# Third attention: starting the first score steps during the value projection, and deferring the last query rotation on VectorE

A Trainium2 kernel in raw Bass, reviewed for correctness before it was run.

## The reference

~~~python
import jax, jax.numpy as jnp
from jax import lax
import numpy as np
D_MODEL = 1024
BATCH = 1
SEQ = 512
DEPTH = 2
CHUNK = 64
Q_BLOCK = 128
HEAD_DIM = 64
A_HEADS = D_MODEL // HEAD_DIM
A_KV_HEADS = 4
IDX_HEADS = 8
IDX_DIM = 64
TOPK_MAX = 256
B_HEADS = D_MODEL // HEAD_DIM
D_FF = 4 * D_MODEL
ROPE_THETA = 10000.0
EPS = 1e-6
N_A = DEPTH // 2
N_B = DEPTH - N_A
A_Q = A_HEADS * HEAD_DIM
A_KV = A_KV_HEADS * HEAD_DIM
A_QI = IDX_HEADS * IDX_DIM
A_IN = A_Q + 2 * A_KV + A_QI + IDX_DIM + IDX_HEADS
A_SPLITS = [A_Q, A_Q + A_KV, A_Q + 2 * A_KV, A_Q + 2 * A_KV + A_QI, A_Q + 2 * A_KV + A_QI + IDX_DIM]
B_QK = B_HEADS * HEAD_DIM
B_KV_IN = 2 * B_QK + B_HEADS
def rms_norm(x, g):
    x32 = x.astype(jnp.float32)
    y = x32 * lax.rsqrt(jnp.mean(x32 * x32, axis=-1, keepdims=True) + EPS)
    return (y * g.astype(jnp.float32)).astype(x.dtype)
def apply_rope(x):
    s, d = x.shape[1], x.shape[-1]
    half = d // 2
    inv = 1.0 / (ROPE_THETA ** (jnp.arange(0, d, 2, dtype=jnp.float32) / d))
    ang = jnp.arange(s, dtype=jnp.float32)[:, None] * inv[None, :]
    c = jnp.cos(ang)[None, :, None, :]
    sn = jnp.sin(ang)[None, :, None, :]
    x1 = x[..., :half].astype(jnp.float32)
    x2 = x[..., half:].astype(jnp.float32)
    return jnp.concatenate([x1 * c - x2 * sn, x1 * sn + x2 * c], axis=-1).astype(x.dtype)
def to_blocks(a):
    b, s = a.shape[:2]
    return jnp.moveaxis(a.reshape(b, s // Q_BLOCK, Q_BLOCK, *a.shape[2:]), 1, 0)
def from_blocks(a):
    a = jnp.moveaxis(a, 0, 1)
    return a.reshape(a.shape[0], a.shape[1] * a.shape[2], *a.shape[3:])
def dsa_attention(xn, w_in, w_o):
    b, s, _ = xn.shape
    q, k, v, qi, ki, wi = jnp.split(xn @ w_in, A_SPLITS, axis=-1)
    q = apply_rope(q.reshape(b, s, A_HEADS, HEAD_DIM))
    k = apply_rope(k.reshape(b, s, A_KV_HEADS, HEAD_DIM))
    v = v.reshape(b, s, A_KV_HEADS, HEAD_DIM)
    qi = apply_rope(qi.reshape(b, s, IDX_HEADS, IDX_DIM))
    ki = apply_rope(ki[:, :, None, :])[:, :, 0]
    wi = wi * (IDX_HEADS ** -0.5 * IDX_DIM ** -0.5)
    n_sel = min(TOPK_MAX, s // 4)
    key_pos = jnp.arange(s)
    t_pos = key_pos.reshape(s // Q_BLOCK, Q_BLOCK)
    group = A_HEADS // A_KV_HEADS
    scale = HEAD_DIM ** -0.5
    def block(args):
        qb, qib, wib, tb = args
        limit = (tb // CHUNK + 1) * CHUNK
        admissible = key_pos[None, :] < limit[:, None]
        idx_logits = jnp.einsum('bqhd,bsd->bqhs', qib, ki).astype(jnp.float32)
        score = jnp.einsum('bqhs,bqh->bqs', jax.nn.relu(idx_logits), wib.astype(jnp.float32))
        score = jnp.where(admissible[None], score, -jnp.inf)
        _, sel = lax.top_k(score, n_sel)
        valid = sel < limit[None, :, None]
        k_sel = jax.vmap(lambda kk, ii: kk[ii])(k, sel)
        v_sel = jax.vmap(lambda vv, ii: vv[ii])(v, sel)
        qg = qb.reshape(b, Q_BLOCK, A_KV_HEADS, group, HEAD_DIM)
        logits = jnp.einsum('bqngd,bqknd->bqngk', qg, k_sel).astype(jnp.float32) * scale
        logits = jnp.where(valid[:, :, None, None, :], logits, -jnp.inf)
        p = jax.nn.softmax(logits, axis=-1).astype(v.dtype)
        o = jnp.einsum('bqngk,bqknd->bqngd', p, v_sel)
        return o.reshape(b, Q_BLOCK, A_Q)
    o = lax.map(block, (to_blocks(q), to_blocks(qi), to_blocks(wi), t_pos))
    return from_blocks(o) @ w_o
def shared_kv(h, g_kv, w_kv, b_f):
    b, s, _ = h.shape
    k, v, f_logit = jnp.split(rms_norm(h, g_kv) @ w_kv, [B_QK, 2 * B_QK], axis=-1)
    log_f = jax.nn.log_sigmoid((f_logit + b_f).astype(jnp.float32))
    cum = jnp.moveaxis(jnp.cumsum(log_f, axis=1), 2, 1)
    return (k.reshape(b, s, B_HEADS, HEAD_DIM), v.reshape(b, s, B_HEADS, HEAD_DIM), cum)
def fox_attention(xn, w_q, w_o, k, v, cum):
    b, s, _ = xn.shape
    q = (xn @ w_q).reshape(b, s, B_HEADS, HEAD_DIM)
    key_pos = jnp.arange(s)
    t_pos = key_pos.reshape(s // Q_BLOCK, Q_BLOCK)
    cum_q = to_blocks(jnp.moveaxis(cum, 1, 2))
    scale = HEAD_DIM ** -0.5
    def block(args):
        qb, cqb, tb = args
        logits = jnp.einsum('bqhd,bshd->bhqs', qb, k).astype(jnp.float32) * scale
        decay = jnp.moveaxis(cqb, 1, 2)[..., None] - cum[:, :, None, :]
        causal = key_pos[None, :] <= tb[:, None]
        logits = jnp.where(causal[None, None], logits + decay, -jnp.inf)
        p = jax.nn.softmax(logits, axis=-1).astype(v.dtype)
        o = jnp.einsum('bhqs,bshd->bqhd', p, v)
        return o.reshape(b, Q_BLOCK, B_QK)
    o = lax.map(block, (to_blocks(q), cum_q, t_pos))
    return from_blocks(o) @ w_o
def sq_relu_mlp(xn, w_up, w_down):
    return jnp.square(jax.nn.relu(xn @ w_up)) @ w_down
def first_inputs(seed: int = 0) -> dict:
    key = jax.random.key(seed)
    ks = jax.random.split(key, 16)
    f32 = jnp.float32
    def w(k, shape, fan_in):
        return jax.random.normal(k, shape, f32) * (fan_in ** -0.5)
    def gain(k, shape):
        return 1.0 + 0.01 * jax.random.normal(k, shape, f32)
    return {
        "x": jax.random.normal(ks[0], (BATCH, SEQ, D_MODEL), f32),
        "g_attn_a": gain(ks[1], (N_A, D_MODEL)),
        "w_in_a": w(ks[2], (N_A, D_MODEL, A_IN), D_MODEL),
        "w_o_a": w(ks[3], (N_A, A_Q, D_MODEL), A_Q),
        "g_kv": gain(ks[4], (D_MODEL,)),
        "w_kv_b": w(ks[5], (D_MODEL, B_KV_IN), D_MODEL),
        "b_f": jax.random.uniform(ks[6], (B_HEADS,), f32, minval=1.0, maxval=5.0),
        "g_attn_b": gain(ks[7], (N_B, D_MODEL)),
        "w_q_b": w(ks[8], (N_B, D_MODEL, B_QK), D_MODEL),
        "w_o_b": w(ks[9], (N_B, B_QK, D_MODEL), B_QK),
        "g_mlp": gain(ks[10], (DEPTH, D_MODEL)),
        "w_up": w(ks[11], (DEPTH, D_MODEL, D_FF), D_MODEL),
        "w_down": w(ks[12], (DEPTH, D_FF, D_MODEL), D_FF),
        "g_final": gain(ks[13], (D_MODEL,)),
    }
def first_block(x, g_attn_a, w_in_a, w_o_a, g_kv, w_kv_b, b_f, g_attn_b, w_q_b, w_o_b,
              g_mlp, w_up, w_down, g_final):
    h = x
    k_sh = v_sh = cum_sh = None
    for layer in range(DEPTH):
        if layer < N_A:
            h = h + dsa_attention(rms_norm(h, g_attn_a[layer]), w_in_a[layer], w_o_a[layer])
        else:
            if layer == N_A:
                k_sh, v_sh, cum_sh = shared_kv(h, g_kv, w_kv_b, b_f)
            j = layer - N_A
            h = h + fox_attention(rms_norm(h, g_attn_b[j]), w_q_b[j], w_o_b[j], k_sh, v_sh, cum_sh)
        h = h + sq_relu_mlp(rms_norm(h, g_mlp[layer]), w_up[layer], w_down[layer])
    return rms_norm(h, g_final)
N_MIXERS = 2
N_ATTN_LAYERS = (DEPTH + N_MIXERS - 1) // N_MIXERS
N_GMLP_LAYERS = DEPTH // N_MIXERS
N_HEADS = D_MODEL // HEAD_DIM
N_KV_HEADS = N_HEADS // 4
KV_GROUP = N_HEADS // N_KV_HEADS
Q_WIDTH = N_HEADS * HEAD_DIM
KV_WIDTH = N_KV_HEADS * HEAD_DIM
QKV_WIDTH = Q_WIDTH + 2 * KV_WIDTH
ROPE_PAIRS_AXIS = HEAD_DIM // 4
GRID_W = 64
GMLP_FFN = 6 * D_MODEL
GMLP_HALF = GMLP_FFN // 2
GMLP_CHUNK = 128
GMLP_GROUPS = 16
GMLP_GROUP_WIDTH = GMLP_HALF // GMLP_GROUPS
MLP_HIDDEN = 4 * D_MODEL
N_MOD = 6
def rmsnorm(x, g):
    xf = x.astype(jnp.float32)
    y = xf * lax.rsqrt(jnp.mean(xf * xf, axis=-1, keepdims=True) + EPS)
    return (y * g).astype(x.dtype)
def layernorm(x, g, b):
    xf = x.astype(jnp.float32)
    mu = jnp.mean(xf, axis=-1, keepdims=True)
    xc = xf - mu
    y = xc * lax.rsqrt(jnp.mean(xc * xc, axis=-1, keepdims=True) + EPS)
    return (y * g + b).astype(x.dtype)
def modulate(h, shift, scale):
    return h * (1.0 + scale[:, None, :]) + shift[:, None, :]
def axial_rope_tables(seq_len):
    t = jnp.arange(seq_len, dtype=jnp.int32)
    rows = seq_len // GRID_W
    row = (t // GRID_W - rows // 2).astype(jnp.float32)
    col = (t % GRID_W - GRID_W // 2).astype(jnp.float32)
    inv_freq = ROPE_THETA ** (-jnp.arange(ROPE_PAIRS_AXIS, dtype=jnp.float32) / ROPE_PAIRS_AXIS)
    ang = jnp.concatenate([row[:, None] * inv_freq, col[:, None] * inv_freq], axis=-1)
    return jnp.cos(ang), jnp.sin(ang)
def apply_rope_2(x, cos, sin):
    xp = x.astype(jnp.float32).reshape(*x.shape[:-1], HEAD_DIM // 2, 2)
    x1, x2 = xp[..., 0], xp[..., 1]
    c, s = cos[:, None, :], sin[:, None, :]
    out = jnp.stack([x1 * c - x2 * s, x1 * s + x2 * c], axis=-1)
    return out.reshape(x.shape).astype(x.dtype)
def gqa_attention(h, w_qkv, q_g, k_g, w_o, cos, sin):
    B, T, _ = h.shape
    qkv = h @ w_qkv
    q, k, v = jnp.split(qkv, [Q_WIDTH, Q_WIDTH + KV_WIDTH], axis=-1)
    q = apply_rope_2(rmsnorm(q.reshape(B, T, N_HEADS, HEAD_DIM), q_g), cos, sin)
    k = apply_rope_2(rmsnorm(k.reshape(B, T, N_KV_HEADS, HEAD_DIM), k_g), cos, sin)
    v = v.reshape(B, T, N_KV_HEADS, HEAD_DIM)
    n_blocks = T // Q_BLOCK
    qb = q.reshape(B, n_blocks, Q_BLOCK, N_KV_HEADS, KV_GROUP, HEAD_DIM).transpose(1, 0, 2, 3, 4, 5)
    scale = HEAD_DIM ** -0.5
    def one_block(q_blk):
        s = jnp.einsum('bqkgd,bskd->bkgqs', q_blk, k).astype(jnp.float32) * scale
        p = jax.nn.softmax(s, axis=-1).astype(v.dtype)
        return jnp.einsum('bkgqs,bskd->bqkgd', p, v)
    o = lax.map(one_block, qb)
    o = o.transpose(1, 0, 2, 3, 4, 5).reshape(B, T, Q_WIDTH)
    return o @ w_o
def chunked_gmlp(h, w_in, b_in, ln_g, ln_b, w_s, b_s, w_out):
    B, T, _ = h.shape
    z = jax.nn.gelu(h @ w_in + b_in, approximate=False)
    u, v = jnp.split(z, 2, axis=-1)
    v = layernorm(v, ln_g, ln_b)
    v = v.reshape(B, T // GMLP_CHUNK, GMLP_CHUNK, GMLP_GROUPS, GMLP_GROUP_WIDTH)
    v = jnp.einsum('gpq,bnqgc->bnpgc', w_s, v) + b_s.T[None, None, :, :, None]
    v = v.reshape(B, T, GMLP_HALF)
    return (u * v) @ w_out
def sq_relu_mlp_2(h, w_in, w_out):
    return jnp.square(jax.nn.relu(h @ w_in)) @ w_out
def second_inputs(seed: int = 0) -> dict:
    key = jax.random.key(seed)
    ks = jax.random.split(key, 20)
    def nrm(k, shape, scale):
        return jax.random.normal(k, shape, jnp.float32) * scale
    return {
        "x": nrm(ks[0], (BATCH, SEQ, D_MODEL), 1.0),
        "c": nrm(ks[1], (BATCH, D_MODEL), 1.0),
        "ada_w": nrm(ks[2], (DEPTH, D_MODEL, N_MOD * D_MODEL), 0.5 * D_MODEL ** -0.5),
        "ada_b": nrm(ks[3], (DEPTH, N_MOD * D_MODEL), 0.01),
        "norm1_g": 1.0 + nrm(ks[4], (DEPTH, D_MODEL), 0.05),
        "norm2_g": 1.0 + nrm(ks[5], (DEPTH, D_MODEL), 0.05),
        "attn_w_qkv": nrm(ks[6], (N_ATTN_LAYERS, D_MODEL, QKV_WIDTH), D_MODEL ** -0.5),
        "attn_q_norm_g": 1.0 + nrm(ks[7], (N_ATTN_LAYERS, HEAD_DIM), 0.05),
        "attn_k_norm_g": 1.0 + nrm(ks[8], (N_ATTN_LAYERS, HEAD_DIM), 0.05),
        "attn_w_o": nrm(ks[9], (N_ATTN_LAYERS, Q_WIDTH, D_MODEL), Q_WIDTH ** -0.5),
        "gmlp_w_in": nrm(ks[10], (N_GMLP_LAYERS, D_MODEL, GMLP_FFN), D_MODEL ** -0.5),
        "gmlp_b_in": nrm(ks[11], (N_GMLP_LAYERS, GMLP_FFN), 0.01),
        "gmlp_ln_g": 1.0 + nrm(ks[12], (N_GMLP_LAYERS, GMLP_HALF), 0.05),
        "gmlp_ln_b": nrm(ks[13], (N_GMLP_LAYERS, GMLP_HALF), 0.01),
        "gmlp_w_s": nrm(ks[14], (N_GMLP_LAYERS, GMLP_GROUPS, GMLP_CHUNK, GMLP_CHUNK), GMLP_CHUNK ** -0.5),
        "gmlp_b_s": 1.0 + nrm(ks[15], (N_GMLP_LAYERS, GMLP_GROUPS, GMLP_CHUNK), 0.05),
        "gmlp_w_out": nrm(ks[16], (N_GMLP_LAYERS, GMLP_HALF, D_MODEL), GMLP_HALF ** -0.5),
        "mlp_w_in": nrm(ks[17], (DEPTH, D_MODEL, MLP_HIDDEN), D_MODEL ** -0.5),
        "mlp_w_out": nrm(ks[18], (DEPTH, MLP_HIDDEN, D_MODEL), MLP_HIDDEN ** -0.5),
    }
def second_block(x, c, ada_w, ada_b, norm1_g, norm2_g, attn_w_qkv, attn_q_norm_g,
              attn_k_norm_g, attn_w_o, gmlp_w_in, gmlp_b_in, gmlp_ln_g, gmlp_ln_b,
              gmlp_w_s, gmlp_b_s, gmlp_w_out, mlp_w_in, mlp_w_out):
    cond = jax.nn.silu(c)
    cos, sin = axial_rope_tables(x.shape[1])
    for i in range(DEPTH):
        mod = cond @ ada_w[i] + ada_b[i]
        sh1, sc1, g1, sh2, sc2, g2 = jnp.split(mod, N_MOD, axis=-1)
        h = modulate(rmsnorm(x, norm1_g[i]), sh1, sc1)
        j = i // N_MIXERS
        if i % N_MIXERS == 0:
            y = gqa_attention(h, attn_w_qkv[j], attn_q_norm_g[j], attn_k_norm_g[j],
                              attn_w_o[j], cos, sin)
        else:
            y = chunked_gmlp(h, gmlp_w_in[j], gmlp_b_in[j], gmlp_ln_g[j], gmlp_ln_b[j],
                             gmlp_w_s[j], gmlp_b_s[j], gmlp_w_out[j])
        x = x + g1[:, None, :] * y
        h = modulate(rmsnorm(x, norm2_g[i]), sh2, sc2)
        x = x + g2[:, None, :] * sq_relu_mlp_2(h, mlp_w_in[i], mlp_w_out[i])
    return x
def setup_inputs(seed=0):
    out = dict(first_inputs(seed))
    for name, value in second_inputs(seed + 1).items():
        if name != "x":
            out[name + "_2"] = value
    return out
def reference(
    x, g_attn_a, w_in_a, w_o_a, g_kv, w_kv_b, b_f, g_attn_b, w_q_b, w_o_b, g_mlp, w_up, w_down,
    g_final, c_2, ada_w_2, ada_b_2, norm1_g_2, norm2_g_2, attn_w_qkv_2, attn_q_norm_g_2,
    attn_k_norm_g_2, attn_w_o_2, gmlp_w_in_2, gmlp_b_in_2, gmlp_ln_g_2, gmlp_ln_b_2, gmlp_w_s_2,
    gmlp_b_s_2, gmlp_w_out_2, mlp_w_in_2, mlp_w_out_2,
):
    x = first_block(
        x, g_attn_a, w_in_a, w_o_a, g_kv, w_kv_b, b_f, g_attn_b, w_q_b, w_o_b, g_mlp, w_up,
        w_down, g_final,
    )
    return second_block(
        x, c_2, ada_w_2, ada_b_2, norm1_g_2, norm2_g_2, attn_w_qkv_2, attn_q_norm_g_2,
        attn_k_norm_g_2, attn_w_o_2, gmlp_w_in_2, gmlp_b_in_2, gmlp_ln_g_2, gmlp_ln_b_2,
        gmlp_w_s_2, gmlp_b_s_2, gmlp_w_out_2, mlp_w_in_2, mlp_w_out_2,
    )
_drawn_inputs = setup_inputs
def setup_inputs(seed=0):
    import zlib
    import numpy as np
    out = dict(_drawn_inputs(seed))
    spreads = {}
    factors = {'g_attn_a': 3.299,
     'g_kv': 8.0,
     'g_attn_b': 8.0,
     'g_mlp': 4.682,
     'g_final': 5.289,
     'norm1_g_2': 2.997,
     'attn_q_norm_g_2': 8.0,
     'attn_k_norm_g_2': 8.0,
     'gmlp_b_in_2': 63.414,
     'gmlp_ln_g_2': 40.637,
     'gmlp_ln_b_2': 200.0,
     'gmlp_b_s_2': 43.427,
     'norm2_g_2': 8.0}
    for name, (base, spread) in spreads.items():
        noise = np.random.default_rng([zlib.crc32(name.encode()), seed]).standard_normal(out[name].shape)
        drawn = base * np.exp(spread * noise) if base else spread * noise
        out[name] = __import__('jax').numpy.asarray(drawn.astype(out[name].dtype))
    for name, factor in factors.items():
        out[name] = (out[name] * factor).astype(out[name].dtype)
    return out
~~~

## The kernel before

This version passed the check below.

Parts that the change does not touch are left out, as marked.

~~~python
from contextlib import ExitStack
import numpy as np
import concourse.bass as bass
from concourse import mybir
ALU = mybir.AluOpType
ACT_F = mybir.ActivationFunctionType
F32 = mybir.dt.float32
F32R = mybir.dt.float32r
P = 128
S = 512
D = 1024
NT = S // P
KC = D // P
UC = 256
EPS = 1e-6
ROWS, TURN, SUM = 10, 4, 6
BIG = 1e30
USED = -3e38
SHUT = -1e38
MLP_ORDER = (("u", 0), ("u", 1), ("d", 0), ("u", 2), ("d", 1), ("u", 3), ("d", 2), ("d", 3))
class Gemm:
    def __init__(self, unit, tile, widths, by_token):
# ... lines 23 to 46 left out
GEMM, UNIT_END = gemm_table()
LAST_TILE = GEMM["m3d3"].end
NORMED = ("a", "m0", "kv", "qb", "m1", "c", "m2", "g", "m3")
FILLS = ("a", "ao", "m0", "kv", "qb", "bo", "m1", "c", "co", "m2", "g", "m3")
SHARED = ("a", "m0", "kv", "qb", "m1")
EVENTS = ("oa", "m0", "ob", "m1", "oc", "m2", "go")
# ... lines 53 to 78 left out
def body(nc, ctx, t, consts, out):
    def sem(name):
        return ctx.enter_context(nc.semaphore(name))
    def sb(name, shape, dt=F32, stack=ctx):
        return stack.enter_context(nc.sbuf_tensor(name, shape, dt))
    bank = [ctx.enter_context(nc.psum_tensor(f"bank{i}", [P, 512], F32)) for i in range(8)]
# ... lines 85 to 91 left out
    HT = sb("HT", [P, KC, S])
# ... lines 93 to 105 left out
    MOD = [sb(f"MOD{i}", [P, 48]) for i in range(2)]
    GM = sb("GM", [P, 4, KC])
# ... lines 108 to 117 left out
    ):
# ... lines 119 to 122 left out
        vec_rows.append((R1[row:row + n * len(names), :], rows))
        row += n * len(names)
    for name, src in (("qg", t["attn_q_norm_g_2"]), ("kg", t["attn_k_norm_g_2"])):
        for half in range(2):
# ... lines 127 to 136 left out
    with ExitStack() as region:
        QA = sb("QA", [P, KC, S], F32, region)
        KA = [sb(f"KA{i}", [P, S], F32, region) for i in range(4)]
        VA = sb("VA", [P, NT, 256], F32, region)
        PA = [sb(f"PA{i}", [P, S], F32, region) for i in range(ROWS)]
        TA = [sb(f"TA{i}", [P, 2, S], F32, region) for i in range(3)]
        QI, KI, WI = sb("QI", [P, 4, S], F32, region), sb("KI", [P, S], F32, region), sb("WI", [P, NT, 8], F32, region)
        SC = [sb(f"SC{i}", [P, S], F32, region) for i in range(3)]
        SC2, top = sb("SCW", [P, S], F32, region), sb("top", [P, 8], F32, region)
        RL = [TA[i // 2][:, i % 2, :] for i in range(6)] + [sb(f"RL{i}", [P, S], F32, region) for i in range(6, 8)]
        M = [sb(f"MA{i}", [P, (i + 1) * P], F32, region) for i in range(NT)]
# ... lines 148 to 154 left out
    with ExitStack() as region:
        QB, KB, VB = sb("QB", [P, KC, S], F32, region), sb("KB", [P, KC, S], F32, region), sb("VB", [P, NT, D], F32, region)
        PBB = [sb(f"PBB{i}", [P, S], F32, region) for i in range(ROWS)]
        TB = [sb(f"TB{i}", [P, 2, S], F32, region) for i in range(3)]
        LF, FT = sb("LF", [P, 4, NT * 16], F32, region), sb("FT", [16, S], F32, region)
        CK, PICK = sb("CK", [P, S], F32R, region), sb("PICK", [P, 16], F32R, region)
        tsum, tri = sb("tsum", [P, S], F32, region), sb("tri", [P, S], F32, region)
    with ExitStack() as region:
        QC = sb("QC", [P, KC, S], F32, region)
        KCC = [sb(f"KC{i}", [P, S], F32, region) for i in range(4)]
        VC = sb("VC", [P, NT, 256], F32, region)
        PC = [sb(f"PC{i}", [P, S], F32, region) for i in range(ROWS)]
        TC = [sb(f"TC{i}", [P, 2, S], F32, region) for i in range(3)]
        rope_b = sb("rope_b", [P, 2, S], F32, region)
        SWC = [sb(f"SWC{i}", [P, S], F32, region) for i in range(3)]
        KH = [sb(f"KH{i}", [P, S], F32, region) for i in range(2)]
        KS = [sb(f"KS{i}", [P, S], F32, region) for i in range(2)]
        RQ = sb("RQ", [P, NT * 16], F32, region)
    with ExitStack() as region:
        VT, wsT = sb("VT", [P, NT, 3072], F32, region), sb("wsT", [P, 16, P], F32, region)
        SIDE = sb("SIDE", [P, 24, P], F32, region)
# ... lines 176 to 178 left out
    with ExitStack() as region:
        O = sb("O", [P, NT, D], F32, region)
# ... lines 181 to 195 left out
    set_done, xsq_done, vec_full, vec_set, silu_exp, silu_step = (
        sem(n) for n in ("set_done", "xsq_done", "vec_full", "vec_set", "silu_exp", "silu_step"))
    held_in, rot_full, rot_sin, rot_cos, rot_sum, rot_sump, key_copy, wi_full, wi_set = (
        sem(n) for n in ("held_in", "rot_full", "rot_sin", "rot_cos", "rot_sum", "rot_sump", "key_copy", "wi_full", "wi_set"))
    swap_in = [sem(f"swap_in{i}") for i in range(3)]
    idx_full, idx_relu, idx_acc, idx_wt, idx_add, sel_step = (sem(n) for n in ("idx_full", "idx_relu", "idx_acc", "idx_wt", "idx_add", "sel_step"))
# ... lines 202 to 214 left out
    def unit_source(u):
# ... lines 216 to 218 left out
        if name[0] == "m":
# ... lines 220 to 222 left out
            at, r0 = (at + g * D, 0) if name[2] == "u" else (at, g * D)
        elif name[:2] == "gu":
            w, at = t["gmlp_w_in_2"][0], at + int(name[2]) * D
        elif name[:2] == "go":
            w, r0 = t["gmlp_w_out_2"][0], int(name[2]) * D
        else:
# ... lines 229 to 257 left out
    HALVES = [g.unit + i for g in GEMM.values() if g.by_token == 2 for i in range(0, len(g.widths), 2)]
    def by_rows(x):
        return x[:].rearrange("p (c h) n -> p c (h n)", h=2)
    def unit_width(u):
        return next(g.widths[u - g.unit] for g in GEMM.values() if g.unit <= u < g.unit + len(g.widths))
    STEPS = [(c, i) for c in range(KC) for i in range(NT)]
    ATT = {"a": 0, "b": 1, "c": 2}
    PROBS, TURNED = {"a": PA, "b": PBB, "c": PC}, {"a": TA, "b": TB, "c": TC}
# ... lines 266 to 275 left out
    def mix_parts(j):
        first, last = (P * j) // 192, (P * j + P - 1) // 192
        return [(0, P, first)] if first == last else [(0, 64, first), (64, 64, last)]
    SIDES = sum(len(mix_parts(j)) for j in range(24))
    MIX_AFTER = {"gu0": {1: (0, 1), 2: (2,), 3: (3,), 4: (4,), 5: (5,), 6: (6, 7)}, "go0": {3: (8,), 5: (9,)}, "go1": {3: (16,), 5: (17,)}, "go2": {}}
    for g in (1, 2):
        MIX_AFTER[f"gu{g}"] = {o: (8 * g + o + 2,) for o in range(6)}
    INDEX_AFTER = {0: ((1, range(8)),), 1: ((2, range(4)),), 2: ((2, range(4, 8)),), 3: ((3, range(4)),), 4: ((3, range(4, 8)),)}
    def rot_adds(r):
        return (None, r - 4) if 5 <= r <= 12 else (r + 1 if r < 5 else r - 7, None)
    ROT_C = {15 + n: what for n, what in enumerate((("q", 0), ("q", 1), ("k", 0), ("q", 2), ("k", 1), ("q", 3), ("q", 4), ("q", 5), ("q", 6), ("q", 7)))}
    ROT_C_AT = {what: r for r, what in ROT_C.items()}
# ... lines 288 to 294 left out
    FREED = freed_table()
    VB_TURN = 0
    def freed(g):
        return FREED[g]
    def tensor_program(pe):
# ... lines 300 to 309 left out
        def wait_bank(g):
            if g >= 4:
                pe_until.wait_ge(*freed(g - 4))
        def fm(name, source, chunk, after=None, first=None):
            hi, lo = source
            gm, o = GEMM[name], 0
            if first:
                s = gm.unit % 2
                for j in range(2):
                    wait_bank(gm.tile + j)
                for c in range(KC):
                    if c % 4 == 0:
                        wait_unit_half(gm.unit, c // 4)
                    first(c)
                    for j in range(2):
                        b = bank[(gm.tile + j) % 4]
# ... lines 326 to 333 left out
                if after:
                    after(0)
                    after(1)
            for i in range(int(first is not None), len(gm.widths)):
                u = gm.unit + i
                s = u % 2
# ... lines 340 to 356 left out
        def tm(name, chunk, after=None):
            gm, o = GEMM[name], 0
            for i, k in enumerate(gm.widths):
                u = gm.unit + i
                s = u % 2
                for q in range(NT):
# ... lines 363 to 376 left out
                    o += 1
        def tm_wide(name, chunk, after=None, first=None):
            gm = GEMM[name]
            if first:
                s = gm.unit % 2
                hi, lo = by_rows(whi[s]), by_rows(wlo[s])
                for q in range(NT):
                    wait_bank(gm.tile + q)
                for c in range(KC // 2):
                    if c % 2 == 0:
                        wait_unit_half(gm.unit, c // 2)
                    first(c)
                    for q in range(NT):
                        pe.matmul(bank[(gm.tile + q) % 4][:], Xhi[:, c, q * P:(q + 1) * P], hi[:, c, :], start=(c == 0), stop=False)
# ... lines 391 to 394 left out
                m.then_inc(half_done, 1)
            for i in range(int(first is not None), len(gm.widths)):
                u, half = gm.unit + i, i % 2
                s = u % 2
# ... lines 399 to 419 left out
        X = (Xhi, Xlo)
# ... lines 421 to 453 left out
        def attention(a, last, heads_q, heads_k, heads_v):
            base, x0 = 64 * ATT[a], fill_base(a + "o")[1]
            end = GEMM[last].end
            def scores(n):
                c, i = STEPS[n]
                w = width(a, i)
                for e in range(2):
                    if TURN <= n < TURN + 2:
                        pe_until.wait_ge(*freed(end - 4 + (score_bank(n, e) - end) % 4))
                    elif n >= 2:
                        pe_until.wait_ge(sc_out, base + 2 * n + e - 3)
                    m = pe.matmul(bank[score_bank(n, e)][:, 0:w], heads_q(2 * c + e, i), heads_k(2 * c + e, w), start=True, stop=(a != "b"))
# ... lines 466 to 472 left out
            def turn(n):
# ... lines 474 to 479 left out
                if n:
                    by_act, by_dve = turned_by(a, 2 * n - 1)
                    pe_until.wait_ge(tr_act, by_act)
                    pe_until.wait_ge(tr_dve, by_dve)
                last = STEPS[n][1] if a != "c" else NT - 1
                for e in range(2):
                    for j in range(last + 1):
# ... lines 487 to 491 left out
            def values(n):
                c, i = STEPS[n]
                by_act, by_dve = turned_by(a, 2 * n + 1)
                pe_until.wait_ge(tr_act, by_act)
# ... lines 496 to 506 left out
                m.then_inc(pv_done, 1)
            def steps(first, to=len(STEPS) + SUM):
                for n in range(first, to):
                    if n < len(STEPS):
                        scores(n)
                    if TURN <= n < len(STEPS) + TURN:
                        turn(n - TURN)
                    if n >= SUM:
                        values(n - SUM)
            return steps
        pe_until.wait_ge(ident_in, 16)
# ... lines 518 to 529 left out
        def chunk_a(c):
            wait_chunk("a", c)
        fm("qi", X, chunk_a, first=lambda c: wait_high("a", c))
        pe_until.wait_ge(vec_set, 1)
        rotation(0)
        def after_ki(o):
            rotation(1)
            pe_until.wait_ge(vec_in, 16 * (len(vec_rows) - 1))
            pe_until.wait_ge(rot_sin, 2)
            pe.transpose(bank[4][:, 0:114], R1, ident[0:114, 0:114]).then_inc(vec_full, 1)
# ... lines 540 to 552 left out
        def index_scores(i, heads):
            w = (i + 1) * P
            for h in heads:
                n, o = 8 * (i - 1) + h, 64 * (h % 2)
                if n == 0:
                    pe_until.wait_ge(rot_sum, 4)
                    pe_until.wait_ge(wi_set, 1)
                    pe_until.wait_ge(vec_set, 3)
                if n == 6:
                    pe_until.wait_ge(rot_sum, 5)
                if n >= 3:
                    pe_until.wait_ge(idx_relu, n - 2)
# ... lines 565 to 575 left out
        pe_until.wait_ge(idx_relu, 24)
        pe_until.wait_ge(rot_sum, 7)
        pe_until.wait_ge(rot_sump, 8)
        pe_until.wait_ge(key_copy, 4)
# ... lines 580 to 585 left out
        def mlp(m):
# ... lines 587 to 597 left out
            for stage, (f, g) in enumerate(MLP_ORDER):
                name, done = f"m{m}{f}{g}", lambda o, stage=stage: after(stage, o)
                if f == "u":
                    fm(name, X, lambda c: wait_chunk(f"m{m}", c), done, first=(lambda c: wait_high(f"m{m}", c)) if g == 0 else None)
                else:
                    fm(name, (Hhi[g % 2], Hlo[g % 2]), lambda c, g=g: pe_until.wait_ge(h_lo, 32 * m + 8 * g + c + 1), done)
        mlp(0)
        norm_rows("m0")
        fm("kb", X, lambda c: wait_chunk("kv", c), first=lambda c: wait_high("kv", c))
        fm("fb", X, lambda c: wait_chunk("kv", c))
        def after_vb(o):
# ... lines 609 to 626 left out
        def after_qb(o):
# ... lines 628 to 630 left out
            if o >= 4:
                steps_b(o - 4, o - 3)
        fm("qb", X, lambda c: wait_chunk("qb", c), after_qb, first=lambda c: wait_high("qb", c))
        steps_b(4)
        fm("ob", X, lambda c: wait_chunk("bo", c))
# ... lines 636 to 640 left out
            pe.matmul(bank[6 + n][:], head_mean[:], KS[n][:], start=True, stop=True).then_inc(hn_full, 1)
        def query_means(c):
            pe_until.wait_ge(held_in, 18 + c)
            if c == 0:
                pe_until.wait_ge(hn_root, 1)
            for i in range(NT):
                m = pe.matmul(bank[6][:, 16 * i + 2 * c:16 * i + 2 * c + 2], tmp[c % 2][:, i * P:(i + 1) * P], head_mean[:, 0:P:64], start=True, stop=True)
            m.then_inc(qn_sum, 1)
        def after_kc(o):
            if o == 0:
                pe_until.wait_ge(z_recip, 1)
                to_rows(bank[5], zcol[:, NT:2 * NT], z_rows)
        fm("kc", X, lambda c: wait_chunk("c", c), after_kc, first=lambda c: wait_high("c", c))
        def after_qc(o):
            if o == 0:
                key_means(0)
                key_means(1)
                return
            query_means(o - 1)
        fm("qc", X, lambda c: wait_chunk("c", c), after_qc)
        steps_c = attention("c", "vc",
                            lambda h, i: QC[64 * (h % 2):64 * (h % 2) + 64, h // 2, i * P:(i + 1) * P],
                            lambda h, w: KCC[h // 4][64 * (h % 2):64 * (h % 2) + 64, 0:w],
                            lambda h, j: VC[:, j, 64 * (h // 4):64 * (h // 4) + 64])
        def after_vc(o):
            if o == 0:
                query_means(7)
            if o == 2:
                pe_until.wait_ge(rot_sum, 17)
                pe_until.wait_ge(key_copy, 8)
                pe_until.wait_ge(qn_root, 1)
                steps_c(0, 2)
            if o == 3:
                steps_c(2, 4)
        tm("vc", lambda c: wait_chunk("c", c), after_vc)
        steps_c(4)
        fm("oc", X, lambda c: wait_chunk("co", c))
        norm_rows("oc")
        mlp(2)
        norm_rows("m2")
        def after_gv(o):
            if o in (5, 9, 13, 17):
                k = (o - 5) // 4
                pe_until.wait_ge(ws_in[k % 2], 16 * (k // 2 + 1))
                if k >= 2:
                    pe_until.wait_ge(ws_set, k - 1)
                for g in range(4):
                    m = pe.transpose(bank[4 + k % 2][:, g * P:(g + 1) * P], tmp[k % 2][:, g * P:(g + 1) * P], ident[:])
                m.then_inc(ws_full, 1)
            if o == 18:
                pe_until.wait_ge(ln_in, 32)
                pe_until.wait_ge(ws_set, 3)
                pe.transpose(bank[4][:, 0:48], tmp[2][0:48, 0:P], ident[0:48, 0:48]).then_inc(ln_full, 1)
            if o == 19:
                pe_until.wait_ge(ws_set, 5)
                for k in range(4):
                    pe.matmul(bank[4 + k][:], ones[:], wsT[:, 4 * k:4 * k + 4, :].rearrange("p g q -> p (g q)"), start=True, stop=True).then_inc(sum_full, 1)
        tm_wide("gv", lambda c: wait_chunk("g", c), after_gv, first=lambda c: wait_high("g", c))
        def mix(j):
            b, parts = bank[4 + j % 4], mix_parts(j)
            if j < 4:
                pe_until.wait_ge(side_set, SIDES)
            else:
# ... lines 704 to 710 left out
        for g in range(3):
# ... lines 712 to 718 left out
            fm(f"go{g}", (Yhi, Ylo), lambda c, g=g: pe_until.wait_ge(y_lo, 8 * g + c + 1), after_go,
               first=lambda c, g=g: pe_until.wait_ge(y_hi, 8 * g + c + 1))
        norm_rows("go")
        mlp(3)
        for i in range(NT):
            for half in range(2):
                n = 2 * i + half
                b = bank[(LAST_TILE + n) % 4]
                if n < 4:
                    wait_bank(LAST_TILE + n)
                elif n % 2:
                    pe_until.wait_ge(o_dve, n // 2 - 1)
                else:
# ... lines 732 to 737 left out
    def scalar_program(act):
        act_until = Until(act)
        def split(u):
            src, k = raw[u % 2], unit_width(u)
            for half in range(2):
                c0, c1 = 4 * half, 4 * half + 4
                if half == 0:
                    act_until.wait_ge(raw_in[u % 2], 16 * (u // 2 + 1))
                    if u - 2 in HALVES:
                        act_until.wait_ge(half_done, HALVES.index(u - 2) + 1)
                    elif u >= 2:
                        act_until.wait_ge(tile_done, UNIT_END[u - 2])
                act.activation(whi[u % 2][:, c0:c1, 0:k], src[:, c0:c1, 0:k], ACT_F.Copy).then_inc(hi_done, 1)
        def units(name, evacuate, ahead=0):
            gm, o = GEMM[name], 0
            for i, n in enumerate(gm.tiles_of):
                if ahead <= i < len(UNIT_END) - gm.unit - 1:
                    split(gm.unit + i + 1)
                for _ in range(n):
# ... lines 757 to 794 left out
        def hold(name, r0, rows=P):
            def evacuate(o):
                g, r = GEMM[name].tile + o, r0 + o
                wait_tile(g)
                if r >= 3:
                    by_dve, by_pool = rot_adds(r - 3)
                    if by_dve:
                        act_until.wait_ge(rot_sum, by_dve)
                    else:
                        act_until.wait_ge(rot_sump, by_pool)
                act.activation(held[r % 3][0:rows, :], bank[g % 4][0:rows, :], ACT_F.Copy).then_inc(held_in, 1)
            return evacuate
        def copy_keys(keys, n):
            act_until.wait_ge(rot_sum, n)
            for k in keys:
                act.activation(k[64:128, :], k[0:64, :], ACT_F.Copy).then_inc(key_copy, 1)
        def attend(a, first=0, to=len(STEPS) + SUM + 1):
            base = 64 * ATT[a]
            for n in range(first, to):
                if TURN <= n < len(STEPS) + TURN:
                    w = width(a, STEPS[n - TURN][1])
                    for h in range(2):
                        r = 2 * (n - TURN) + h
                        if r % 4:
# ... lines 819 to 821 left out
                            act.activation(by_heads(TURNED[a][r // 2 % 3][:, h, :], w), by_heads(bank[4 + h][:], w), ACT_F.Copy).then_inc(tr_act, 1)
                if n < len(STEPS):
                    w = width(a, STEPS[n][1])
                    for r in (2 * n, 2 * n + 1):
                        p, st = PROBS[a][r % ROWS], stat[:, r % ROWS, :]
                        act_until.wait_ge(sc_out, base + r + 1)
                        act.activation(p[:, 0:w], p[:, 0:w], ACT_F.Exp, bias=st[:, 0:1], scale=-1.0, accum_out=st[:, 1:2]).then_inc(ex_done, 1)
                if n > SUM and (n - SUM) % NT == 0:
                    c = (n - SUM) // NT - 1
                    act_until.wait_ge(pv_done, 32 * ATT[a] + n - SUM)
                    act.activation(Xhi[:, c, :], bank[6 + c % 2][:], ACT_F.Copy).then_inc(x_hi, 1)
        def mlp(m, last=None):
# ... lines 834 to 905 left out
        units("va", evac_va)
        attend("a")
        units("oa", lambda o: square("oa", GEMM["oa"].tile + o, o))
        root("oa")
# ... lines 910 to 944 left out
        def evac_qb(o):
            keep_heads("qb", QB)(o)
            if o >= 4:
                attend("b", o - 4, o - 3)
        units("qb", evac_qb)
        attend("b", 4)
        units("ob", lambda o: square("ob", GEMM["ob"].tile + o, o))
        root("ob")
# ... lines 953 to 964 left out
            wait_tile(g)
            act.activation(KH[n][:], bank[g % 4][:], ACT_F.Copy)
            act.activation(KS[n][:], bank[g % 4][:], ACT_F.Square).then_inc(held_in, 1)
        units("kc", evac_kc)
        def evac_qc(o):
            g = GEMM["qc"].tile + o
            if o == 1:
                for n in range(2):
                    act_until.wait_ge(hn_full, n + 1)
                    act.activation(KS[n][:], bank[6 + n][:], ACT_F.Sqrt, bias=eps[:, 0:1]).then_inc(hn_root, 1)
            if o in (5, 6):
                copy_keys(KCC[2 * o - 10:2 * o - 8], ROT_C_AT["k", o - 5] - 7)
            if o in (2, 3):
                act_until.wait_ge(hn_out, o - 1)
                swap(ROT_C_AT["k", o - 2])
            wait_tile(g)
            if o >= 2:
                act_until.wait_ge(qn_sum, o - 1)
            if o >= 3:
                act_until.wait_ge(rot_sum, ROT_C_AT["q", o - 3] - 7)
            act.activation(held[o % 3][:], bank[g % 4][:], ACT_F.Copy, scale=VEC["qg"])
            act.activation(tmp[o % 2][:], bank[g % 4][:], ACT_F.Square).then_inc(held_in, 1)
            act_until.wait_ge(held_in, 18 + o)
            swap(ROT_C_AT["q", o])
        units("qc", evac_qc)
        def evac_vc(o):
            g = GEMM["vc"].tile + o
            if o == 2:
                act_until.wait_ge(qn_sum, KC)
                act.activation(RQ[:], bank[6][:, 0:NT * 16], ACT_F.Sqrt, bias=eps[:, 0:1]).then_inc(qn_root, 1)
            wait_tile(g)
            act.activation(VC[:, o, :], bank[g % 4][:, 0:256], ACT_F.Copy).then_inc(copied, 1)
            if o == 2:
                attend("c", 0, 2)
        units("vc", evac_vc)
        attend("c", 2)
        units("oc", lambda o: square("oc", GEMM["oc"].tile + o, o))
        root("oc")
        fill("m2", mod(0, 3), GEMM["oc"].end)
        mlp(2)
        root("m2")
        fill("g", mod(1, 0), GEMM["m2u3"].end)
        def evac_gv(o):
            i, at = o % 4, S * (o // 4)
            act_until.wait_ge(gv_add, o + 1)
            act.activation(VT[:, i, at:at + S], VT[:, i, at:at + S], ACT_F.Gelu).then_inc(gv_act, 1)
        units("gv", evac_gv)
        split(GEMM["gu0"].unit + 1)
        act_until.wait_ge(gv_stat, 28)
        act.activation(rsv[:], mv[:, :, 1], ACT_F.Sqrt, bias=eps[:, 0:1]).then_inc(gv_root, 1)
        act_until.wait_ge(gv_stat, 30)
        for f in range(6):
            z = VT[:, 3, 512 * f:512 * f + 512]
            act.activation(z, z, ACT_F.Identity, bias=nmr[:, 3:4], scale=rsv[:, 3:4]).then_inc(vn_act, 1)
        def mix_out(j):
            act_until.wait_ge(mix_q, j + 1)
            if j % 8 == 0 and j:
                act_until.wait_ge(tile_done, GEMM[f"go{j // 8 - 1}"].end)
            act.activation(Yhi[:, j % 8, :], held[j % 3][:], ACT_F.Copy).then_inc(y_hi, 1)
        for g in range(3):
            def evac_gu(o, g=g):
# ... lines 1026 to 1041 left out
    def vector_program(dve):
# ... lines 1043 to 1102 left out
        def wait_rows(e):
            dve_until.wait_ge(rows_full, 2 * EVENTS.index(e) + 3)
        def rotation_sin(r, rope, rows=P):
            if r < 15:
                dve_until.wait_ge(rot_full, r + 1)
                src = bank[4]
            else:
                src, landing, whole = swapped(r)
                dve_until.wait_ge(landing, whole)
            dve_until.wait_ge(rope_in, 16 if r < 15 else 32)
            if r >= 2:
                by_dve, by_pool = rot_adds(r - 2)
                if by_dve:
                    dve_until.wait_ge(rot_sum, by_dve)
                else:
                    dve_until.wait_ge(rot_sump, by_pool)
            dve.tensor_tensor(tmp[2 + r % 2][0:rows, :], src[0:rows, :], rope[0:rows, 1, :], ALU.mult).then_inc(rot_sin, 1)
        def rotation_sum(r, dst):
            dve_until.wait_ge(rot_cos, r + 1)
            dve_until.wait_ge(rot_sin, r + 1)
            dve.tensor_tensor(dst, rotated(r)[:], tmp[2 + r % 2][:], ALU.add).then_inc(rot_sum, 1)
        def rotation_keys(r, keys):
            dve_until.wait_ge(rot_cos, r + 1)
            dve_until.wait_ge(rot_sin, r + 1)
            for i in range(2):
                d = dve.tensor_tensor(keys[i][0:64, :], rotated(r)[64 * i:64 * i + 64, :], tmp[2 + r % 2][64 * i:64 * i + 64, :], ALU.add)
            d.then_inc(rot_sum, 1)
        def attend(a, mask):
            base, hi0 = 64 * ATT[a], fill_base(a + "o")[0]
            for n in range(len(STEPS) + SUM + 1):
                if n < len(STEPS):
                    i = STEPS[n][1]
                    w = width(a, i)
                    for r in (2 * n, 2 * n + 1):
                        p, st = PROBS[a][r % ROWS], stat[:, r % ROWS, :]
                        b = bank[score_bank(n, r % 2)]
                        dve_until.wait_ge(sc_full, base + r + 1)
                        if r >= ROWS:
                            dve_until.wait_ge(tr_full, base + 2 * (n + 1) - ROWS)
                        mk = mask(i, w)
                        if mk is None:
                            at = 16 * i + 2 * STEPS[n][0] + r % 2
                            dve.tensor_scalar(p[:, 0:w], b[:, 0:w], RQ[:, at:at + 1], None, ALU.mult, ALU.min, accum_out=st[:, 0:1]).then_inc(sc_out, 1)
                        else:
                            dve.tensor_tensor_reduce(p[:, 0:w], b[:, 0:w], mk, -0.125, 3e38, ALU.add, ALU.min, st[:, 0:1]).then_inc(sc_out, 1)
                if TURN <= n < len(STEPS) + TURN and (n - TURN) % 2 == 0:
                    r = 2 * (n - TURN)
                    w = width(a, STEPS[n - TURN][1])
                    dve_until.wait_ge(tr_full, base + r + 1)
                    if r >= 6:
                        dve_until.wait_ge(pv_done, 32 * ATT[a] + r // 2 - 2)
                    dve.tensor_copy(by_heads(TURNED[a][r // 2 % 3][:, 0, :], w), by_heads(bank[4][:], w)).then_inc(tr_dve, 1)
                if 1 <= n < len(STEPS) + 1:
                    w = width(a, STEPS[n - 1][1])
                    r = 2 * n - 2
                    p, both = PROBS[a][r % ROWS], stat[:, r % ROWS:r % ROWS + 2, :]
                    dve_until.wait_ge(ex_done, base + r + 2)
                    dve.reciprocal(both[:, :, 2], both[:, :, 1]).then_inc(rc_done, 1)
                    if n % 2 == 0:
                        dve_until.wait_ge(rc_done, base // 2 + n)
                        dve.tensor_scalar(p[:, 0:w], p[:, 0:w], both[:, 0, 2:3], None, ALU.mult).then_inc(pn_dve, 1)
                if n > SUM and (n - SUM) % NT == 0:
                    c = (n - SUM) // NT - 1
                    dve_until.wait_ge(x_hi, hi0 + c + 1)
                    dve.tensor_tensor(Xlo[:, c, :], bank[6 + c % 2][:], Xhi[:, c, :].bitcast(F32), ALU.subtract).then_inc(x_lo, 1)
# ... lines 1168 to 1238 left out
        pieces = [(i, k) for i in range(1, NT) for k in range(0 if i == 1 else 8, 25)]
        def select(first, end):
            for i, k in pieces[first:end]:
                w, s = (i + 1) * P, SC[i - 1]
                if k < 8:
# ... lines 1244 to 1269 left out
        def rotation_a(n):
            if n == 2:
# ... lines 1272 to 1276 left out
                for half in range(2):
                    d = dve.tensor_tensor(KI[64 * half:64 * half + 64, :], held[2][0:64, :], tmp[2][0:64, :], ALU.add)
                d.then_inc(rot_sum, 1)
                return
            rotation_sin(n, rope_a)
            if n < 5:
                rotation_sum(n, QI[:, (0, 1, 1, 2, 3)[n], :])
            elif n >= 13:
                rotation_keys(n, KA[2 * (n - 13):2 * (n - 13) + 2])
        rotation_a(0)
# ... lines 1287 to 1301 left out
        rotation_a(3)
        cuts = (0, 12, 20, 27, 34, 41, 45, 48, 52, 55, 58, len(pieces))
        for o in range(11):
            rotation_a(4 + o)
            select(cuts[o], cuts[o + 1])
        def mask_a(i, w):
            dve_until.wait_ge(sel_step, mask_at[i])
            return M[i][:, 0:w]
        attend("a", mask_a)
        for o in range(KC):
            add_to_h(GEMM["oa"].tile + o, o, halves=(o == KC - 1))
# ... lines 1313 to 1321 left out
        dve_until.wait_ge(f_full, 1)
        dve_until.wait_ge(vec_in, 16 * (len(vec_rows) - 1))
        dve.tensor_tensor(LF[:, 0, :].rearrange("p (i h) -> p i h", h=16), bank[5][:, 0:NT * 16].rearrange("p (i h) -> p i h", h=16),
                          bf[:].unsqueeze(1).to_broadcast([P, NT, 16]), ALU.add).then_inc(f_in, 1)
# ... lines 1326 to 1347 left out
        dve_until.wait_ge(rows_kept, 1)
        fill("qb", VEC["g_attn_b"], None, rstd)
        dve_until.wait_ge(tsum_in, 32)
        attend("b", lambda i, w: tri[:, 384 - i * P:384 - i * P + w])
        for o in range(KC):
            add_to_h(GEMM["ob"].tile + o, o, halves=(o == KC - 1))
            add_square("ob", o)
        recip("ob")
        wait_rows("ob")
        fill("m1", VEC["g_mlp1"], None, bank[6])
        mlp(1)
        recip("m1")
        dve_until.wait_ge(z_root, 2)
        dve.reciprocal(zcol[:, NT:2 * NT], zcol[:, 0:NT]).then_inc(z_recip, 1)
        wait_rows("m1")
        dve_until.wait_ge(gain_set, 5)
        fill("c", FG, mod(0, 0), bank[4])
        def key_norm(n):
            dve_until.wait_ge(hn_root, n + 1)
            dve.reciprocal(KS[n][:], KS[n][:]).then_inc(hn_rec, 1)
            dve_until.wait_ge(hn_rec, n + 1)
            dve.scalar_tensor_tensor(KH[n][:], KH[n][:], VEC["kg"], KS[n][:], ALU.mult, ALU.mult).then_inc(hn_out, 1)
        def rotation_c(r):
            kind, n = ROT_C[r]
            rotation_sin(r, rope_b)
            if kind == "k":
                rotation_keys(r, KCC[2 * n:2 * n + 2])
            else:
                rotation_sum(r, QC[:, n, :])
        def final_norm(o):
            dve_until.wait_ge(h_set, h_at[o])
            dve.scalar_tensor_tensor(HT[:, o, :], HT[:, o, :], VEC["g_final"][:, o:o + 1], bank[5][:], ALU.mult, ALU.mult).then_inc(h_set, 1)
            h_written(o)
        dve_until.wait_ge(z_rows, 1)
        final_norm(0)
        final_norm(1)
        key_norm(0)
        key_norm(1)
        for r in range(15, 25):
            rotation_c(r)
            if 16 <= r < 22:
                final_norm(r - 14)
        dve_until.wait_ge(qn_root, 1)
        dve.reciprocal(RQ[:], RQ[:]).then_inc(qn_set, 1)
        dve_until.wait_ge(qn_set, 1)
        dve.tensor_scalar(RQ[:], RQ[:], -0.125, None, ALU.mult).then_inc(qn_set, 1)
        dve_until.wait_ge(qn_set, 2)
        attend("c", lambda i, w: None)
        for o in range(KC):
            add_to_h(GEMM["oc"].tile + o, o, mod(0, 2), halves=(o == KC - 1))
            add_square("oc", o)
        recip("oc")
        wait_rows("oc")
        fill("m2", GM[:, 1, :], mod(0, 3), bank[6])
        mlp(2, mod(0, 5))
        recip("m2")
        wait_rows("m2")
        fill("g", GM[:, 2, :], mod(1, 0), bank[6])
        dve_until.wait_ge(rowa_in, 16)
        for o in range(GEMM["gv"].tiles):
            i, at, g = o % 4, S * (o // 4), GEMM["gv"].tile + o
            if o in (6, 10, 14, 18):
                k = (o - 6) // 4
                dve_until.wait_ge(ws_full, k + 1)
                dve.tensor_copy(wsT[:, 4 * k:4 * k + 4, :].rearrange("p g q -> p (g q)"), bank[4 + k % 2][:]).then_inc(ws_set, 1)
            if o == 19:
                dve_until.wait_ge(ln_full, 1)
                dve.tensor_copy(LNV[:], bank[4][:, 0:48]).then_inc(ws_set, 1)
            if o == 20:
                for j in range(24):
                    for p0, rows, gr in mix_parts(j):
                        dve_until.wait_ge(ws_set, 5)
                        dve_until.wait_ge(bs_in, 16)
                        dve_until.wait_ge(sum_full, gr // 4 + 1)
                        dve.scalar_tensor_tensor(
# ... lines 1423 to 1478 left out
    def gpsimd_program(pool):
# ... lines 1480 to 1486 left out
        def units(name, each=None):
            gm, o = GEMM[name], 0
            for i, n in enumerate(gm.tiles_of):
                if gm.unit + i + 1 < len(UNIT_END):
                    split(gm.unit + i + 1)
                for _ in range(n):
# ... lines 1493 to 1500 left out
        def rotation(r, rope, rows=P):
# ... lines 1502 to 1508 left out
            if 5 <= r <= 12:
                pool_until.wait_ge(rot_cos, r + 1)
                pool_until.wait_ge(rot_sin, r + 1)
                pool.tensor_tensor(QA[:, r - 5, :], held[r % 3][:], tmp[2 + r % 2][:], ALU.add).then_inc(rot_sump, 1)
        def attend(a):
            for n, (c, i) in enumerate(STEPS):
                w = width(a, i)
                pool_until.wait_ge(rc_done, 32 * ATT[a] + n + 1)
# ... lines 1517 to 1538 left out
        units("va", lambda o: rotation(14, rope_a) if o == 0 else None)
        attend("a")
        units("oa")
        fill("m0")
# ... lines 1543 to 1551 left out
        units("qb")
        attend("b")
        units("ob")
        fill("m1")
# ... lines 1556 to 1563 left out
        units("vc", lambda o: rotation(ROT_C_AT["q", 7], rope_b) if o == 0 else None)
        attend("c")
        units("oc")
        mlp(2)
# ... lines 1568 to 1572 left out
    def sync_program(sp):
# ... lines 1574 to 1600 left out
        gv = GEMM["gv"].unit
        for u in range(2, len(UNIT_END)):
            if u == GEMM["m0u1"].unit:
                sp_until.wait_ge(tile_done, GEMM["oa"].tile + 1)
# ... lines 1605 to 1636 left out
def shape_constants():
# ... lines 1638 to 1642 left out
    rope_a = np.stack([np.tile(c, (4, 1)), np.concatenate([-s, s, -s, s])], 1)
# ... lines 1644 to 1664 left out
def kernel(**inputs):
# ... lines 1666 to 1671 left out
    for name in inputs:
        a = _np.ascontiguousarray(inputs[name])
        arrays[f"in_{name}"] = a
        t[name] = nc.dram_tensor(f"in_{name}", a.shape, _mybir.dt.from_np(a.dtype), kind="ExternalInput").ap()
    for name, a in shape_constants().items():
        a = _np.ascontiguousarray(a)
        arrays[f"const_{name}"] = a
        consts[name] = nc.dram_tensor(f"const_{name}", a.shape, _mybir.dt.from_np(a.dtype), kind="ExternalInput").ap()
    out = nc.dram_tensor("out_0", (1, S, D), F32, kind="ExternalOutput").ap()
# ... lines 1681 to 1684 left out
~~~

## The change

The third attention's first four steps need only query chunk 0 and the first key pair, so they need not wait until all eight query chunks are rotated. TensorE now issues score step 0 after value tile 1, step 1 after tile 2 and steps 2 and 3 after tile 3, and waits for the last rotation only before step 4. ScalarE computes `RQ` one tile earlier and takes the matching exponentials between its evacuations. VectorE runs attention steps 0 to 3 first, then the sum for query chunk 7, then the remaining steps.

~~~diff
--- before.py
+++ after.py
@@ -664,16 +664,15 @@
                             lambda h, j: VC[:, j, 64 * (h // 4):64 * (h // 4) + 64])
         def after_vc(o):
             if o == 0:
                 query_means(7)
-            if o == 2:
-                pe_until.wait_ge(rot_sum, 17)
+            if o == 1:
                 pe_until.wait_ge(key_copy, 8)
                 pe_until.wait_ge(qn_root, 1)
-                steps_c(0, 2)
-            if o == 3:
-                steps_c(2, 4)
+            if o:
+                steps_c(o - 1, o if o < 3 else 4)
         tm("vc", lambda c: wait_chunk("c", c), after_vc)
+        pe_until.wait_ge(rot_sum, 17)
         steps_c(4)
         fm("oc", X, lambda c: wait_chunk("co", c))
         norm_rows("oc")
         mlp(2)
@@ -988,15 +987,15 @@
             swap(ROT_C_AT["q", o])
         units("qc", evac_qc)
         def evac_vc(o):
             g = GEMM["vc"].tile + o
-            if o == 2:
+            if o == 1:
                 act_until.wait_ge(qn_sum, KC)
                 act.activation(RQ[:], bank[6][:, 0:NT * 16], ACT_F.Sqrt, bias=eps[:, 0:1]).then_inc(qn_root, 1)
+            if o >= 2:
+                attend("c", o - 2, o - 1)
             wait_tile(g)
             act.activation(VC[:, o, :], bank[g % 4][:, 0:256], ACT_F.Copy).then_inc(copied, 1)
-            if o == 2:
-                attend("c", 0, 2)
         units("vc", evac_vc)
         attend("c", 2)
         units("oc", lambda o: square("oc", GEMM["oc"].tile + o, o))
         root("oc")
@@ -1126,11 +1125,11 @@
             dve_until.wait_ge(rot_sin, r + 1)
             for i in range(2):
                 d = dve.tensor_tensor(keys[i][0:64, :], rotated(r)[64 * i:64 * i + 64, :], tmp[2 + r % 2][64 * i:64 * i + 64, :], ALU.add)
             d.then_inc(rot_sum, 1)
-        def attend(a, mask):
+        def attend(a, mask, first=0, to=len(STEPS) + SUM + 1):
             base, hi0 = 64 * ATT[a], fill_base(a + "o")[0]
-            for n in range(len(STEPS) + SUM + 1):
+            for n in range(first, to):
                 if n < len(STEPS):
                     i = STEPS[n][1]
                     w = width(a, i)
                     for r in (2 * n, 2 * n + 1):
@@ -1371,9 +1370,9 @@
             kind, n = ROT_C[r]
             rotation_sin(r, rope_b)
             if kind == "k":
                 rotation_keys(r, KCC[2 * n:2 * n + 2])
-            else:
+            elif n < KC - 1:
                 rotation_sum(r, QC[:, n, :])
         def final_norm(o):
             dve_until.wait_ge(h_set, h_at[o])
             dve.scalar_tensor_tensor(HT[:, o, :], HT[:, o, :], VEC["g_final"][:, o:o + 1], bank[5][:], ALU.mult, ALU.mult).then_inc(h_set, 1)
@@ -1391,9 +1390,11 @@
         dve.reciprocal(RQ[:], RQ[:]).then_inc(qn_set, 1)
         dve_until.wait_ge(qn_set, 1)
         dve.tensor_scalar(RQ[:], RQ[:], -0.125, None, ALU.mult).then_inc(qn_set, 1)
         dve_until.wait_ge(qn_set, 2)
-        attend("c", lambda i, w: None)
+        attend("c", lambda i, w: None, 0, 4)
+        rotation_sum(24, QC[:, 7, :])
+        attend("c", lambda i, w: None, 4)
         for o in range(KC):
             add_to_h(GEMM["oc"].tile + o, o, mod(0, 2), halves=(o == KC - 1))
             add_square("oc", o)
         recip("oc")
~~~

## The check

The check is the build for the chip, then a run in the instruction-level simulator with its race detector on. The run must end, and the outputs must be finite and agree with the reference within bounds. The ways it can end:

A. it passes
B. a data race: two accesses to the same memory (SBUF, PSUM or DRAM) that nothing orders, a PSUM bank conflict among them
C. a semaphore race: a wait that different increments can meet, or an increment or clear that is not ordered with a wait and can change what the wait sees
D. deadlock or hang: instructions wait on each other for ever, whether the build finds the cycle, the simulator stops, or the run times out
E. NaN or inf turns up in an output or on the way
F. wrong values: finite, but they differ from the reference by more than the check allows
G. a read of memory that was never written or still holds another tile's data, or an access out of bounds
H. the build refuses the kernel: no space, an operand or instruction that the hardware rules do not allow, or a check of the builder such as low-precision accumulation
I. the chip stops the program with an error

## The review, before the run

**Operands of the early scores.** Steps 0 to 3 are all `c = 0`, so they read `QC[:, 0]` and `KCC[0]`. The remaining wait `key_copy, 8` needs both `copy_keys` calls, and the second waits for `rot_sum` 19 - 7 = 12. Rotation 15 (query 0) gives count 8 and rotation 17 (key 0) gives count 10, so both operands are ready. `QC[:, 1]` to `QC[:, 7]` are read only after `pe_until.wait_ge(rot_sum, 17)`. Safe.

**Counts.** VectorE alone increments `rot_sum`, in program order. Rotation 24 is still the seventeenth sum, only later. `rotation_c` skips only `n == 7`, and the explicit `rotation_sum(24, QC[:, 7, :])` replaces it. Its inputs, the rotated hold buffer and `tmp[2]`, have no other visible user before then. Safe.

**Deadlock.**
- `query_means(7)` runs in `after_vc(0)`, so ScalarE's `qn_sum` wait at tile 1 is met.
- `qn_root` then releases step 0 on TensorE and the `RQ` arithmetic on VectorE.
- ScalarE's step 0 exponential, before value tile 2, needs scores issued after tile 1. Step 1, before tile 3, needs those issued after tile 2.
- VectorE's last wait in trips 0 to 3 is `ex_done` for step 2. ScalarE reaches it in `attend("c", 2)` after the four value copies.
- Only then does `rot_sum` reach 17, and TensorE waits for it after issuing step 3. No cycle.

**`attend` split on VectorE.** The ranges 0..4 and 4..end cover every trip once. `sc_out`, `rc_done` and `pn_dve` keep their order. Safe.

**PSUM banks.** Value tiles still occupy banks 0 to 3. Steps 4 and 5 wait for `freed(...)` on those banks, so steps before `TURN` must use banks 4 to 7. Steps 0 and 1 take no score-bank wait; steps 2 and 3 reuse their banks after `sc_out`. Steps 0 and 1 therefore write all four upper banks, relying on earlier waits.
- Bank 6 holds the query means. ScalarE reads it into `RQ` before `qn_root`. Safe.
- Bank 7 holds a key mean, read by ScalarE before `hn_root`, earlier on the same engine. Safe.
- Bank 4 was read by `fill("c", ..., bank[4])`, ordered through the chunk waits. Safe.
- Bank 5 holds the broadcast row factor that `final_norm(o)` reads as `bank[5][:]`.

**Bank 5 in detail.** VectorE runs `final_norm(r - 14)` after `rotation_c(r)` for `16 <= r < 22`. The last one, `final_norm(7)`, follows rotation 21, whose sum makes `rot_sum` 14. The old wait for 17 placed all of these reads before the first score.

Without it, the strongest visible chain into TensorE is as follows. `evac_qc(7)` waits for `ROT_C_AT["q", 4] - 7` = 14. It raises `held_in` to 25, which `query_means(7)` awaits; then come `qn_sum`, the square root and `qn_root`. That chain proves the sum of rotation 21 finished and stops one instruction short of `final_norm(7)`.

`key_copy` proves only 12. A swap-buffer reuse wait with three buffers would prove at most `rot_sin` of rotation 21, which is also earlier. The bank waits for value tiles 0 to 2 go back to query tiles 4 to 6, no later than this chain. No visible wait covers the `h_set` of `final_norm(7)`, or `rot_sin` or `rot_sum` of rotation 22.

The score matmul into bank 5 is therefore unordered against a VectorE read of that bank. The Trainium skill's "PSUM — Partial Sum Buffer" requires semaphore guards by bank and quadrant and calls a TensorE write against a VectorE read a collision. In simulated time the read probably ends first, which would leave the values right, but a detector that follows semaphore order should report the pair. This is the place that deserves the least trust.

**Numerics, shapes, uninitialised reads.** The arithmetic is unchanged. `RQ` is fully written before VectorE inverts it, because `qn_sum` must reach `KC`.

Chances: A 0.17, B 0.73, C 0.02, D 0.04, E 0.01, F 0.01, G 0.01, H 0.01, I 0.00.
Forecast: B

## The result

The version failed with a data race.

~~~text
PsumBankConflict: PSUM bank conflict (core 0): PE WRITE(bank5) and the earlier DVE READ(bank5) both use PSUM bank 5, partitions 0-31, and nothing orders them: the earlier instruction is DVE instruction #1411 and engine PE is only synchronized with DVE instructions through #1410. Two engines may not access one 2048-byte PSUM bank within the same 32-partition quadrant at the same time, reads included and whether or not their bytes overlap (here partitions 0-127 on DVE and 0-127 on PE): the bank is one single-ported RAM per partition and the hardware does not arbitrate. On trn2 the NEFF runs to completion and NRT reports TRAINIUM_NC_ERROR_TYPE_PSUM_COLLISION (NRT_EXEC_COMPLETED_WITH_ERR, code 1004), a colliding read can return corrupted data and a colliding Activation or DVE write is mostly dropped; measured for every pairing of a PE write, an Activation read or write and a DVE read or write in one block, clean across quadrants and across banks. Order the two with a semaphore wait, or put them on different banks. (neuron-cc's scheduler fences such pairs, in a pass concourse does not run; Tile serializes the accesses to each PSUM bank.)
Prior Instruction I-20259 : DVE TensorScalarPtr out=[dt.float32@HT_set+3584:[[4096, 128], [1, 512]]] in=[dt.float32@HT_set+3584:[[4096, 128], [1, 512]], dt.float32@V1_set+47:[[114, 128], [1, 1]], dt.float32@bank5_set:[[512, 128], [1, 512]]] op0=AluOpType.mult reverse0=False op1=AluOpType.mult reverse1=False apply_transpose=False is_tensor_scalar_addr=False is_scalar_tensor_tensor=True is_tensor_tensor_scan=False negate_second_output=False  update:S[h_set]++1
Current Instruction I-7345 :  PE Matmult out=[dt.float32@bank5_set:[[512, 128], [1, 512]]] in=[dt.float32@KC0_set+32768:[[512, 64], [1, 512]], dt.float32@QC_set+262144:[[4096, 64], [1, 128]]] start_tensor_calc=True stop_tensor_calc=True tile_size=(64, 128) tile_position=(64, 0)  update:S[sc_full]++1
~~~

## The repair

A later version passed the same check. Against the failing version:

~~~diff
--- before.py
+++ after.py
@@ -660,18 +660,19 @@
         fm("qc", X, lambda c: wait_chunk("c", c), after_qc)
         steps_c = attention("c", "vc",
                             lambda h, i: QC[64 * (h % 2):64 * (h % 2) + 64, h // 2, i * P:(i + 1) * P],
                             lambda h, w: KCC[h // 4][64 * (h % 2):64 * (h % 2) + 64, 0:w],
                             lambda h, j: VC[:, j, 64 * (h // 4):64 * (h // 4) + 64])
         def after_vc(o):
             if o == 0:
                 query_means(7)
             if o == 1:
+                pe_until.wait_ge(rot_sum, 16)
                 pe_until.wait_ge(key_copy, 8)
                 pe_until.wait_ge(qn_root, 1)
             if o:
                 steps_c(o - 1, o if o < 3 else 4)
         tm("vc", lambda c: wait_chunk("c", c), after_vc)
         pe_until.wait_ge(rot_sum, 17)
         steps_c(4)
         fm("oc", X, lambda c: wait_chunk("co", c))
         norm_rows("oc")
~~~

## Why

**The two instructions.** The earlier one in the message is a VectorE instruction on `HT_set+3584`. Since 3584 = 7 × 512, that is `HT[:, 7, :]`. It multiplies by `bank5_set` and increments `h_set`, so it is `final_norm(7)`, whose body reads `bank[5][:]`.

The later one is a TensorE matmul into bank 5. Its key operand starts at 32768 = 64 × 512 in `KC0`. Its query operand starts at 262144 = 64 × 4096 in `QC`, with no column offset. Partition 64, chunk 0 and columns 0 to 127 give `h = 1`, `i = 0`. This is the second matmul of score step 0, issued from `after_vc(1)`.

**What ordered them before.** VectorE runs `rotation_c(r)` for r = 15 to 24, and `if 16 <= r < 22: final_norm(r - 14)`. So `final_norm(7)` stands directly after rotation 21. For these rotations `rot_sum` reaches r - 7, which is 14 after rotation 21 and 17 after rotation 24. The old `pe_until.wait_ge(rot_sum, 17)` came before the first score, so every read of bank 5 by `final_norm` had finished. Its evident operand role is the rotated queries, but it also guarded the bank.

**What the change left.** That wait moved behind `tm("vc", ...)`, just before `steps_c(4)`. In `after_vc(1)`, before step 0, the visible waits are `key_copy, 8` and `qn_root, 1`.

- `key_copy` reaches 8 only after `rot_sum` 12.
- `qn_root` follows `qn_sum`, then `query_means(7)`, then `held_in` 25, then `evac_qc(7)`. That last one waits for `ROT_C_AT["q", 4] - 7` = 14.

So TensorE knows of the sum of rotation 21 and nothing later. The message says this in numbers: the read is DVE instruction #1411, and PE is synchronized only through #1410. That #1410 is the sum of rotation 21 is inferred from code order.

**The repair.** It adds `pe_until.wait_ge(rot_sum, 16)` in `if o == 1:`, ahead of step 0. Count 16 is the sum of rotation 23, which VectorE issues after `final_norm(7)`. TensorE's matmuls start in program order, so the wait stands before every score of this attention. It is a real order between the read and the write, not a way to quiet the detector. The later version passed.

The printed repair contains that line only. The new ScalarE placement, the ranges of `attend` on VectorE and the deferred sum stay as they were, so none of them needed correcting to pass this check.

**The choice of number.** Count 15, the sum of rotation 22, is also issued after `final_norm(7)` and should order this pair too (not run). Count 17 would not do there. On TensorE the wait would precede the step 0 scores. On VectorE `rotation_sum(24, QC[:, 7, :])` comes after `attend("c", lambda i, w: None, 0, 4)`, which needs those scores. Each engine would wait for the other (not run).

**Not settled.** The evidence does not show how much time separated the read and the write, or whether the failing version's values were right.

## On a chip

Possibly: by the PSUM page, a TensorE write that overlaps a VectorE read in one bank and quadrant raises `PSUM_COLLISION`, the run completes with status 1004, and the colliding read can return wrong data, which here would go into `HT[:, 7, :]`. Whether the two would overlap in time on a chip is not shown; nothing in the visible code prevents it.

## The review in hindsight

The forecast was B, with the right bank and the right pair of instructions. The deciding step was to ask, for each of the four upper banks that the early scores overwrite, who had used it last and which wait proves that use finished. Banks 4, 6 and 7 closed; bank 5 led to `final_norm(r - 14)`.

The review then worked out the surviving chain in numbers, `ROT_C_AT["q", 4] - 7` = 14, and concluded that it "stops one instruction short of `final_norm(7)`". The message's #1411 against #1410 agrees with that. It also kept the question of values apart from the question of order, which is why it chose B and not F.

## What to carry to other kernels

When a wait is moved later or lowered because its named data is not needed yet, list everything else it ordered, including earlier reads, by the engine that raises the semaphore, of PSUM banks about to be overwritten. For each such bank, find the last access by each other engine and compute the highest semaphore count the writer still proves for that engine; being one instruction short is a race. If the moved wait has to be replaced, check that the new count proves that last access finished, as one raised by it, by a later compute instruction of the same engine or at the end of a chain of waits from one of these does, and that it is raised before anything that depends on what the waiting engine does after the wait.
